# Transformer block: gated recurrence, forget-gate attention and a squared-ReLU MLP

A Trainium2 kernel in raw Bass, and a series of changes to it. Each change is traced through the code, then its result is given.

The kernel runs `project`, `recurrence`, `attention` and `mix_and_mlp`, which hand results on mainly through DRAM tensors. In each, SP moves data by DMA, PE does matmuls and transposes into PSUM, and DVE, ScalarE and Pool do the rest of the arithmetic, every engine with its own instruction stream. In `attention`, each of eight heads has 24 score items. For an item, PE fills `s_ps[s % 2]`, DVE adds the gate row from `cb` and takes a running minimum, and ScalarE applies `Exp` to a row once its last item is scored; transposed blocks of `p` feed the product with the values. Counting semaphores such as `s_ready`, `scored`, `t_ready` and `fin` order the engines, with wait values computed from the head index and the position inside the head.

## The inputs

The reference program's inputs, by name, type and shape:

~~~text
x: float32 [1, 2048, 1024]
lower_bounds: float32 [1, 512]
norm1_w: float32 [1, 1024]
w_in: float32 [1, 1024, 3592]
fox_f_bias: float32 [1, 8]
q_norm_w: float32 [1, 64]
k_norm_w: float32 [1, 64]
hgrn_norm_w: float32 [1, 128]
w_out: float32 [1, 1024, 1024]
norm2_w: float32 [1, 1024]
w_up: float32 [1, 1024, 4096]
w_down: float32 [1, 4096, 1024]
~~~

## The kernel

This version passes the check below. Parts that the changes do not touch are left out, as marked.

~~~python
from contextlib import ExitStack
import concourse.bass as bass
from concourse import mybir
F32 = mybir.dt.float32
F32R = mybir.dt.float32r
ALU = mybir.AluOpType
ACT = mybir.ActivationFunctionType
AX = mybir.AxisListType
P = 128
BANK = 512
S = 2048
DM = 1024
DT = DM // P
TT = S // P
HH = 4
FH = 8
FD = 64
DFF = 4 * DM
EPS = 1e-6
NT = 5
V_, FQ_, FK_, FV_, G_ = range(NT)
class Ring:
    def __init__(self, slots):
        self.slots = slots
    def slot(self, n):
        return n % self.slots
    def landed(self, n):
        return 16 * (n // self.slots + 1)
def wait_alone(eng, sem, value, passed):
    eng.wait_ge(sem, value)
    eng.sem_inc(passed, 1)
def three_pass(nc, out, l_hi, l_lo, r_hi, r_lo, first, last):
    nc.tensor.matmul(out, l_hi, r_hi, start=first, stop=False)
    nc.tensor.matmul(out, l_hi, r_lo, start=False, stop=False)
    return nc.tensor.matmul(out, l_lo, r_hi, start=False, stop=last)
def constants(nc, ctx, inp):
    def sb(name, shape, dt=F32):
        return ctx.enter_context(nc.sbuf_tensor(name, shape, dt))
    c = {
        "ident": sb("ident", [P, P]),
        "neg_half": sb("neg_half", [P, FH]),
        "eps_dm": sb("eps_dm", [P, 1]),
        "eps_fd": sb("eps_fd", [P, FH]),
        "eps_p": sb("eps_p", [P, 1]),
        "lb": sb("lb", [P, HH]),
        "one_minus_lb": sb("one_minus_lb", [P, HH]),
        "ff_logit": sb("ff_logit", [P, TT, FH]),
        "hgrn_w": sb("hgrn_w", [P, P]),
        "qk_w": sb("qk_w", [P, 2, FD]),
    }
    small_in = ctx.enter_context(nc.semaphore("small_in"))
    pool_step = ctx.enter_context(nc.semaphore("const_pool_step"))
    act_step = ctx.enter_context(nc.semaphore("const_act_step"))
    lb_step = ctx.enter_context(nc.semaphore("const_lb_step"))
# ... lines 55 to 57 left out
        def _(sp):
            with nc.allow_non_contiguous_dma(reason="512 values"):
                sp.dma_start(c["lb"][:], inp["lower_bounds"].rearrange("l (h p) -> p (l h)", p=P)).then_inc(small_in, 16)
            sp.dma_start(c["hgrn_w"][:], bcast(inp["hgrn_norm_w"], P)).then_inc(small_in, 16)
            sp.dma_start(c["qk_w"][:, 0, :], bcast(inp["q_norm_w"], FD)).then_inc(small_in, 16)
            sp.dma_start(c["qk_w"][:, 1, :], bcast(inp["k_norm_w"], FD)).then_inc(small_in, 16)
            sp.wait_ge(small_in, 64)
        @block.gpsimd
        def _(pool):
            nc.gpsimd.memset(c["neg_half"][:], -0.5)
            nc.gpsimd.memset(c["eps_dm"][:], DM * EPS)
            nc.gpsimd.memset(c["eps_fd"][:], FD * EPS)
            nc.gpsimd.memset(c["eps_p"][:], P * EPS)
            nc.gpsimd.memset(c["ident"][:], 0.0).then_inc(pool_step, 1)
            pool.wait_ge(pool_step, 1)
            nc.gpsimd.affine_select(out=c["ident"][:], in_=c["ident"][:], compare_op=ALU.not_equal, fill=1.0,
                                    base=0, pattern=[[-1, P]], channel_multiplier=1).then_inc(pool_step, 1)
            pool.wait_ge(pool_step, 2)
        @block.vector
        def _(dve):
            dve.wait_ge(small_in, 64)
            nc.vector.tensor_tensor(lb_work[:, 0, :], c["lb"][:], c["lb"][:], ALU.subtract).then_inc(lb_step, 1)
            nc.vector.tensor_scalar(c["qk_w"][:, 0, :], c["qk_w"][:, 0, :], -1.0, None, ALU.mult)
            nc.vector.tensor_scalar(c["qk_w"][:, 1, :], c["qk_w"][:, 1, :], float(FD) ** 0.5, None, ALU.mult)
            nc.vector.tensor_scalar(c["hgrn_w"][:], c["hgrn_w"][:], float(P) ** 0.5, None, ALU.mult)
            dve.wait_ge(act_step, 1)
            nc.vector.reciprocal(lb_work[:, 2, :], lb_work[:, 1, :]).then_inc(lb_step, 1)
            dve.wait_ge(lb_step, 2)
            nc.vector.tensor_tensor(lb_work[:, 0, :], lb_work[:, 1, :], lb_work[:, 2, :], ALU.mult).then_inc(lb_step, 1)
            dve.wait_ge(lb_step, 3)
            nc.vector.tensor_tensor(c["lb"][:], lb_work[:, 0, :], lb_work[:, 0, :], ALU.subtract).then_inc(lb_step, 1)
            dve.wait_ge(lb_step, 4)
            nc.vector.tensor_scalar(c["one_minus_lb"][:], c["lb"][:], -1.0, 1.0, ALU.mult, ALU.add).then_inc(lb_step, 1)
            dve.wait_ge(lb_step, 5)
        @block.scalar
        def _(act):
            act.wait_ge(lb_step, 1)
            nc.scalar.activation(lb_work[:, 1, :], lb_work[:, 0, :], ACT.Exp).then_inc(act_step, 1)
            act.wait_ge(act_step, 1)
    return c
def bcast(row, n):
    return bass.AP(tensor=row.tensor, offset=row.offset, ap=[[0, P], [1, n]])
def project(nc, ctx, c, inp, tok_out, ch_out):
    NW = 16
    NRAW = 2
    CH = 7
    COLS = [1024, 2048, 2560, 3072, 1536, 0, 512]
    FF = 3584
    raw_ring, x_ring = Ring(NRAW), Ring(2)
    def sem(name):
        return ctx.enter_context(nc.semaphore("p_" + name))
    x_in = [sem(f"x_in{k}") for k in range(2)]
    raw_in = [sem(f"raw_in{k}") for k in range(NRAW)]
    stored = [sem(f"stored{k}") for k in range(4)]
    w1_in, ff_in, squared, rstd_step, scaled, tp_ready = (sem(n) for n in ("w1_in", "ff_in", "squared", "rstd_step", "scaled", "tp_ready"))
    ht_hi_done, ht_lo_done, w_hi_done, w_lo_done, w_used = (sem(n) for n in ("ht_hi", "ht_lo", "w_hi", "w_lo", "w_used"))
    ffw_hi_done, ffw_lo_done, w1_scaled = sem("ffw_hi"), sem("ffw_lo"), sem("w1_scaled")
    acc_ready, banks_free, act_out, summed, qk_rstd, dve_step = (
        sem(n) for n in ("acc_ready", "banks_free", "act_out", "summed", "qk_rstd", "dve_step"))
    with ExitStack() as own:
        def sb(name, shape, dt=F32):
            return own.enter_context(nc.sbuf_tensor("p_" + name, shape, dt))
# ... lines 120 to 129 left out
        acc = own.enter_context(nc.psum_tensor("p_acc", [P, 4, BANK], F32))
        tp = own.enter_context(nc.psum_tensor("p_tp", [P, 4, BANK], F32))
# ... lines 132 to 134 left out
        block = own.enter_context(nc.Block())
        def each_group(eng, body):
            with eng.Fori(0, 3) as i:
                for j in range(4):
                    body(i, j, False)
# ... lines 140 to 148 left out
            def load_x(t, slot):
                sp.dma_start(xt[:, slot, :], x_tiles[t]).then_inc(x_in[slot], 16)
            def load_piece(m):
                ch, d = divmod(m, 8)
                if m >= NRAW:
                    sp.wait_ge(w_lo_done, m - NRAW + 1)
                sp.dma_start(raw[:, m % NRAW, :], w_in[:, d, COLS[ch]:COLS[ch] + BANK]).then_inc(raw_in[m % NRAW], 16)
# ... lines 156 to 228 left out
            def tile_hi(t, slot):
                act.wait_ge(tp_ready, t + 1)
                nc.scalar.copy(ht_hi[:, :, bass.ds(t * P, P)], tpv[:, slot]).then_inc(ht_hi_done, 1)
# ... lines 232 to 267 left out
        def _(dve):
# ... lines 269 to 272 left out
            def tile_lo(t, slot):
                dve.wait_ge(ht_hi_done, t + 1)
                nc.vector.tensor_tensor(ht_lo[:, :, bass.ds(t * P, P)], tpv[:, slot],
                                        ht_hi[:, :, bass.ds(t * P, P)].bitcast(F32), ALU.subtract).then_inc(ht_lo_done, 1)
            dve.sem_inc(banks_free, 4)
            dve.wait_ge(w1_in, 16)
            nc.vector.tensor_scalar(w1[:], w1[:], float(DM) ** 0.5, None, ALU.mult).then_inc(w1_scaled, 1)
# ... lines 280 to 379 left out
LV = 7
UN = BANK // P
def recurrence(nc, ctx, c, tok_in, ch_in, mix_out):
    def sem(name):
        return ctx.enter_context(nc.semaphore("r_" + name))
    q_in, f_in, v_in, g_in = ([sem(f"{n}_in{k}") for k in range(4)] for n in "qfvg")
    stored = [sem(f"stored{k}") for k in range(2)]
    (zeroed, mask_step, masks_done, k_done, lnf_done, b_done, eb_done, d_done, e_done, ql_done, kl_done, a_ready, pm_done,
     asum_step, kdt_ready, kdt_done, kdv_ready, s_done, o_ready, osq_done, orstd, fin) = (sem(n) for n in (
         "zeroed", "mask_step", "masks_done", "k_done", "lnf_done", "b_done", "eb_done", "d_done", "e_done", "ql_done",
         "kl_done", "a_ready", "pm_done", "asum_step", "kdt_ready", "kdt_done", "kdv_ready", "s_done", "o_ready",
         "osq_done", "orstd", "fin"))
    with ExitStack() as own:
        def sb(name, shape, dt=F32):
            return own.enter_context(nc.sbuf_tensor("r_" + name, shape, dt))
        def ps(name, shape):
            return own.enter_context(nc.psum_tensor("r_" + name, shape, F32))
# ... lines 397 to 415 left out
        def halves(ap, lvl):
            w = 64 >> lvl
            return ap.rearrange("p (n two w) -> p n two w", two=2, w=w)
        def each_head(eng, prologue, unit, epilogue):
            prologue()
            with eng.Fori(0, HH - 1) as h:
                for u in range(4):
                    unit(h, u, True)
                epilogue(h)
            for u in range(4):
                unit(HH - 1, u, u < 3)
            epilogue(HH - 1)
        def nxt(h, u, by=1):
            return h + (u + by) // 4, (u + by) % 4
        @block.sync
        def _(sp):
            def load(h, u):
                sp.dma_start(q[:, u, :], ch_in[0, h, :, u * BANK:(u + 1) * BANK]).then_inc(q_in[u], 16)
                sp.dma_start(f[:, u, :], ch_in[1, h, :, u * BANK:(u + 1) * BANK]).then_inc(f_in[u], 16)
                for dst, group, done in ((v, V_, v_in), (g, G_, g_in)):
                    src = tok_in[group, u * UN:(u + 1) * UN, :, bass.ds(h * P, P)].rearrange("t p e -> p t e")
                    sp.dma_start(dst[:, u], src).then_inc(done[u], 16)
            def prologue():
                for u in range(3):
                    load(0, u)
            def unit(h, u, more):
                sp.wait_ge(fin, 16 * h + 4 * u + 4)
                dst = mix_out[u * UN:(u + 1) * UN, :, bass.ds(h * P, P)].rearrange("t p e -> p t e")
                sp.dma_start(dst, mix[:, u % 2]).then_inc(stored[u % 2], 16)
                if more and not (isinstance(h, int) and u > 0):
                    load(*nxt(h, u, 3))
            each_head(sp, prologue, unit, lambda h: None)
            for n in range(2):
                sp.wait_ge(stored[n], 16 * 2 * HH)
        @block.gpsimd
        def _(pool):
            def prologue():
# ... lines 453 to 468 left out
                pool.wait_ge(mask_step, step)
                pool.sem_inc(masks_done, 1)
                pool.wait_ge(zeroed, 1)
                for part in range(4):
# ... lines 473 to 500 left out
            def out_rstd(h, i):
                n = 16 * h + i
                s = slice(i % 2, i % 2 + 1)
                pool.wait_ge(osq_done, n + 1)
                pool.wait_ge(fin, n - 1 if i >= 2 else 16 * h)
                nc.gpsimd.tensor_tensor(ors[:, s], oss[:, s], c["eps_p"][:], ALU.add).then_inc(orstd, 1)
                pool.wait_ge(orstd, 2 * n + 1)
# ... lines 508 to 554 left out
            def prologue():
                for part in range(4):
                    prepare(0, 0, part)
            each_head(act, prologue, unit, lambda h: square_out(h, 15))
        @block.vector
        def _(dve):
# ... lines 561 to 607 left out
            def finish(h, i):
# ... lines 609 to 614 left out
                nc.vector.scalar_tensor_tensor(mix[:, u % 2, ch, :], o_ps[i % 2][:, 0:P], ors[:, i % 2:i % 2 + 1],
                                               g[:, u, ch, :], ALU.mult, ALU.mult).then_inc(fin, 1)
            def unit(h, u, more):
                for part in range(4):
# ... lines 619 to 635 left out
            def epilogue(h):
                finish(h, 14)
                finish(h, 15)
            each_head(dve, prologue, unit, epilogue)
        @block.tensor
        def _(pe):
# ... lines 642 to 652 left out
            def output(h, i):
                n, u, ch = 16 * h + i, i // 4, i % 4
                t = slice(ch * P, ch * P + P)
                if ch == 0:
                    pe.wait_ge(v_in[u], 16 * (h + 1))
                pe.wait_ge(asum_step, 3 * n + 3)
                pe.wait_ge(fin, n - 1 if i >= 2 else 16 * h)
                m = nc.tensor.matmul(o_ps[i % 2][:, 0:P], pm[:, i % 2, 0, :], v[:, u, ch, :], start=True, stop=i == 0)
                if i > 0:
# ... lines 662 to 664 left out
            def unit(h, u, more):
                for part in range(4):
# ... lines 667 to 675 left out
                    if part == 0:
                        pe.wait_ge(v_in[u], 16 * (h + 1))
                    nc.tensor.matmul(kdv_ps[:, 0:P], kdt[:, i % 2, :], v[:, u, part, :], start=True, stop=True).then_inc(kdv_ready, 1)
            each_head(pe, lambda: None, unit, lambda h: output(h, 15))
KB = S // P
QG = KB // 4
SW = 2 * BANK
FAR = 2.0 ** 100
class Head:
    def __init__(self, n, slot, half):
        self.n, self.slot, self.half = n, slot, half
    def next(self):
        return Head(self.n + 1, 1 - self.slot, self.half + self.slot)
    def last(self):
        return Head(self.n - 1, 1 - self.slot, self.half - 1 + self.slot)
S_ITEMS = sum(1 if i * P + P <= SW else 2 for i in range(KB))
T_ITEMS = sum(4 * g + 4 for g in range(QG))
PREP = 8
def head_order(first, last):
    order = []
    for g in range(QG):
        scores = []
        for i in range(4 * g, 4 * g + 4):
            parts = 1 if (i + 1) * P <= SW else 2
            scores += [("score", i, part, part == parts - 1) for part in range(parts)]
        before = g == 0
        tg = (g - 1) % QG
        blocks = [] if before and first else [("block", tg, kb, before) for kb in range(4 * tg + 4)]
        if blocks:
            blocks += [("flush",), ("copy", tg, before)]
        if not last:
            blocks += [("prep", u) for u in {1: range(6), 2: range(6, PREP)}.get(g, ())]
        order.append(("step", g))
        done = 0
        for k, item in enumerate(scores):
            order.append(item)
            upto = len(blocks) * (k + 1) // len(scores)
            order += blocks[done:upto]
            done = upto
        if not (before and first):
            order.append(("fold", tg, before))
    return order
TAIL = [("block", QG - 1, kb, True) for kb in range(KB)] + [("flush",), ("copy", QG - 1, True), ("fold", QG - 1, True)]
def attention(nc, ctx, c, inp, tok_in, cum_dram, mix_out):
    def sem(name):
        return ctx.enter_context(nc.semaphore("a_" + name))
    names = ("bias_in", "gate_dve", "gate_act", "gate_pe", "gate_pool", "cum_stored", "consts_done", "q_in", "k_in", "v_in",
             "s_ready", "scored", "p_ready", "t_ready", "t_hi", "t_lo", "v_hi_done", "v_cut", "pv_done", "o_copied", "o_ready", "fin",
             "recip")
    sems = {n: sem(n) for n in names}
    (bias_in, gate_dve, gate_act, gate_pe, gate_pool, cum_stored, consts_done, q_in, k_in, v_in, s_ready, scored, p_ready,
     t_ready, t_hi, t_lo, v_hi_done, v_cut, pv_done, o_copied, o_ready, fin, recip_done) = (sems[n] for n in names)
    passed_dve, passed_pool, passed_sp = sem("passed_dve"), sem("passed_pool"), sem("passed_sp")
    cb_in = [sem(f"cb_in{n}") for n in range(2)]
    stored = [sem(f"stored{n}") for n in range(2)]
    with ExitStack() as own:
        def sb(name, shape, dt=F32):
            return own.enter_context(nc.sbuf_tensor("a_" + name, shape, dt))
        def ps(name, shape):
            return own.enter_context(nc.psum_tensor("a_" + name, shape, F32))
        kst, q1, q2 = (sb(n, [P, 2, S], F32R) for n in ("kst", "q1", "q2"))
        vcat = sb("vcat", [P, 2, KB, P], F32R)
        cb = sb("cb", [P, 2, S])
        qraw, kraw = (sb(n, [P, KB, 2, FD]) for n in ("qraw", "kraw"))
        vraw = sb("vraw", [P, KB, FD])
        p = sb("p", [P, 2, 4, S])
        pt_hi, pt_lo = sb("pt_hi", [P, 2, BANK], F32R), sb("pt_lo", [P, 2, BANK], F32R)
        ot = sb("ot", [P, BANK])
        stage = sb("stage", [P, 2, KB, FD])
        low = sb("low", [P, KB, 2])
        total, recip = sb("total", [P, QG, 4]), sb("recip", [P, QG, 4])
        ident_r, beyond_r, beyond = sb("ident_r", [P, P], F32R), sb("beyond_r", [P, P], F32R), sb("beyond", [P, P])
        fold = sb("fold", [P, FD])
        bias = sb("bias", [P, FH])
# ... lines 750 to 754 left out
        with nc.Block() as block:
            @block.sync
            def _(sp):
                sp.dma_start(bias[:], bcast(inp["fox_f_bias"], FH)).then_inc(bias_in, 16)
                sp.wait_ge(gate_dve, 8)
                for t in range(TT):
                    sp.dma_start(cum_dram[:, t * P:(t + 1) * P], gz[t * FH:(t + 1) * FH, :]).then_inc(cum_stored, 16)
                sp.wait_ge(cum_stored, 16 * TT)
            @block.gpsimd
            def _(pool):
                nc.gpsimd.iota(gi[:], pattern=[[1, P]], base=0, channel_multiplier=-1).then_inc(gate_pool, 1)
                nc.gpsimd.memset(beyond[:], 0.0).then_inc(gate_pool, 1)
                pool.wait_ge(gate_pool, 2)
                nc.gpsimd.affine_select(out=beyond[:], in_=beyond[:], compare_op=ALU.is_ge, fill=FAR, base=0,
                                        pattern=[[-1, P]], channel_multiplier=1).then_inc(gate_pool, 1)
                pool.wait_ge(consts_done, 2)
                nc.gpsimd.affine_select(out=prefix[:], in_=prefix[:], compare_op=ALU.is_gt, fill=0.0, base=0,
                                        pattern=[[1, P]], channel_multiplier=-1).then_inc(gate_pool, 1)
                pool.wait_ge(gate_pool, 4)
            @block.scalar
            def _(act):
                act.wait_ge(gate_dve, 1)
                nc.scalar.activation(gy[:], gx[:], ACT.Abs).then_inc(gate_act, 1)
                act.wait_ge(gate_act, 1)
                nc.scalar.activation(gy[:], gy[:], ACT.Exp, scale=-1.0).then_inc(gate_act, 1)
                act.wait_ge(gate_act, 2)
                nc.scalar.activation(gy[:], gy[:], ACT.Ln, bias=1.0).then_inc(gate_act, 1)
                act.wait_ge(gate_act, 3)
            @block.vector
            def _(dve):
                xv = gx[:].rearrange("p (t h) -> p t h", h=FH)
                dve.wait_ge(bias_in, 16)
                nc.vector.tensor_tensor(xv, c["ff_logit"][:], bias[:].unsqueeze(1).broadcast_to([P, TT, FH]),
                                        ALU.add).then_inc(gate_dve, 1)
                nc.vector.tensor_copy(ident_r[:], c["ident"][:])
                nc.vector.tensor_tensor(fold[:], c["ident"][:, 0:FD], c["ident"][:, FD:P], ALU.add)
                dve.wait_ge(gate_pool, 1)
                nc.vector.tensor_scalar(gi[:], gi[:], FH - 1, None, ALU.bitwise_and).then_inc(consts_done, 1)
                dve.wait_ge(consts_done, 1)
                nc.vector.tensor_scalar(prefix[:], gi[:], 0.0, None, ALU.is_equal).then_inc(consts_done, 1)
                dve.wait_ge(gate_pool, 3)
                nc.vector.tensor_copy(beyond_r[:], beyond[:])
                dve.wait_ge(gate_act, 3)
                nc.vector.tensor_scalar(gx[:], gx[:], 0.0, None, ALU.min).then_inc(gate_dve, 1)
                dve.wait_ge(gate_dve, 2)
                nc.vector.tensor_tensor(gx[:], gx[:], gy[:], ALU.subtract).then_inc(gate_dve, 1)
                nc.vector.memset(gz[:], 1.0).then_inc(gate_dve, 1)
                dve.wait_ge(gate_pe, 1)
                dve.wait_ge(gate_dve, 4)
                nc.vector.tensor_tensor_scan(gy[:], gz[:], t_ps[0][:, 0:P], 0.0, ALU.mult, ALU.add).then_inc(gate_dve, 1)
                dve.wait_ge(gate_pe, 2)
                dve.wait_ge(gate_dve, 5)
                nc.vector.tensor_copy(gx[:, 0:1], t_ps[1][:, 0:1]).then_inc(gate_dve, 1)
                dve.wait_ge(gate_dve, 6)
                nc.vector.tensor_scalar(gz[:], gy[:], gx[:, 0:1], None, ALU.add).then_inc(gate_dve, 2)
                dve.wait_ge(gate_dve, 8)
            @block.tensor
            def _(pe):
                pe.wait_ge(gate_dve, 3)
                nc.tensor.transpose(t_ps[0][:, 0:P], gx[:], c["ident"][:]).then_inc(gate_pe, 1)
                pe.wait_ge(gate_dve, 5)
                pe.wait_ge(gate_pool, 4)
                nc.tensor.matmul(t_ps[1][:, 0:1], prefix[:], gy[:, P - 1:P], start=True, stop=True).then_inc(gate_pe, 1)
        block = own_block.enter_context(nc.Block())
        def bases(h):
            first = isinstance(h.n, int) and h.n == 0
            return (S_ITEMS * h.n, PREP if first else (T_ITEMS + PREP) * h.n - PREP,
                    0 if first else T_ITEMS * h.n - KB, 0 if first else QG * h.n - 1)
        def each_head(eng, prologue, run):
            prologue()
            run(Head(0, 0, 0), head_order(True, False), bases(Head(0, 0, 0)))
            with eng.Fori(0, (FH - 2) // 2) as m:
                for h in (Head(2 * m + 1, 1, m), Head(2 * m + 2, 0, m + 1)):
                    run(h, head_order(False, False), bases(h))
            h = Head(FH - 1, 1, FH // 2 - 1)
            run(h, head_order(False, True), bases(h))
            end = Head(FH, 0, FH // 2)
            run(end, TAIL, (S_ITEMS * FH, (T_ITEMS + PREP) * FH - KB, T_ITEMS * FH - KB, QG * FH - 1))
        def owner(h, before):
            return h.last() if before else h
        def tile_parts(i):
            n = (i + 1) * P
            return [min(SW, n - at) for at in range(0, n, SW)]
        def last_item(i):
            return sum(len(tile_parts(k)) for k in range(i + 1))
        @block.sync
        def _(sp):
            def load(h):
                for dst, group, done in ((kraw[:, :, 0, :], FK_, k_in), (kraw[:, :, 1, :], FK_, k_in),
                                         (qraw[:, :, 0, :], FQ_, q_in), (qraw[:, :, 1, :], FQ_, q_in), (vraw[:], FV_, v_in)):
                    sp.dma_start(dst, tok_in[group, :, :, bass.ds(h.n * FD, FD)].rearrange("t p e -> p t e")).then_inc(done, 16)
                row = cum_dram[bass.ds(h.n, 1), :].partition_broadcast(P)
                sp.dma_start(cb[:, h.slot:h.slot + 1, :], row).then_inc(cb_in[h.slot], 16)
            def run(h, order, at):
                n_s, n_t, n_pv, n_f = at
                if order is not TAIL and not (isinstance(h.n, int) and h.n == FH - 1):
                    wait_alone(sp, t_ready, n_t, passed_sp)
                    wait_alone(sp, v_cut, h.n + 1, passed_sp)
                    wait_alone(sp, scored, n_s, passed_sp)
                    load(h.next())
                if not (isinstance(h.n, int) and h.n == 0):
                    b = h.last()
                    wait_alone(sp, fin, QG * h.n, passed_sp)
                    sp.dma_start(mix_out[:, :, bass.ds(b.n * FD + FH * FD, FD)].rearrange("t p e -> p t e"),
                                 stage[:, b.slot]).then_inc(stored[b.slot], 16)
            each_head(sp, lambda: load(Head(0, 0, 0)), run)
            for n in range(2):
                sp.wait_ge(stored[n], 16 * FH // 2)
        @block.gpsimd
        def _(pool):
            def cut_v(h):
                wait_alone(pool, v_in, 16 * (h.n + 1), passed_pool)
                v_hi, v_lo = vcat[:, h.slot, :, 0:FD], vcat[:, h.slot, :, FD:P]
                nc.gpsimd.tensor_copy(v_hi, vraw[:]).then_inc(v_hi_done, 1)
                pool.wait_ge(v_hi_done, h.n + 1)
                nc.gpsimd.tensor_tensor(v_lo, vraw[:], v_hi.bitcast(F32), ALU.subtract).then_inc(v_cut, 1)
            def run(h, order, at):
                if order is not TAIL and not (isinstance(h.n, int) and h.n == FH - 1):
                    pool.wait_ge(pv_done, T_ITEMS * h.n)
                    cut_v(h.next())
            each_head(pool, lambda: cut_v(Head(0, 0, 0)), run)
        @block.scalar
        def _(act):
            def prep(h, u, r, t):
                act.wait_ge(t_ready, t + 1)
                dst = (kst, q1)[u % 2][:, h.slot, u // 2 * BANK:(u // 2 + 1) * BANK]
                nc.scalar.copy(dst, t_ps[r % 2][:]).then_inc(t_hi, 1)
            def run(h, order, at):
                n_s, n_t, n_pv, n_f = at
                r = pv = folds = 0
                for item in order:
                    kind = item[0]
                    if kind == "step" and not (isinstance(h.n, int) and h.n == 0):
                        act.wait_ge(fin, QG * h.n + item[1] - QG + 1)
                    elif kind == "score" and item[3]:
                        i = item[1]
                        act.wait_ge(scored, n_s + last_item(i))
                        row = p[:, i // 4 % 2, i % 4, 0:(i + 1) * P]
                        nc.scalar.activation(row, row, ACT.Exp, scale=-1.0, bias=low[:, i, len(tile_parts(i)) - 1:len(tile_parts(i))],
                                             accum_out=total[:, i // 4, i % 4:i % 4 + 1]).then_inc(p_ready, 1)
                    elif kind == "prep":
                        prep(h.next(), item[1], r, n_t + r)
                        r += 1
                    elif kind == "block":
                        _, g, kb, before = item
                        j0 = max(0, kb - 4 * g) * P
                        act.wait_ge(t_ready, n_t + r + 1)
                        if not (isinstance(h.n, int) and h.n == 0 and pv < 2):
                            act.wait_ge(pv_done, n_pv + pv - 1)
                        nc.scalar.copy(pt_hi[:, pv % 2, j0:], t_ps[r % 2][:, j0:]).then_inc(t_hi, 1)
                        r, pv = r + 1, pv + 1
                    elif kind == "copy":
                        act.wait_ge(pv_done, n_pv + pv)
                        act.wait_ge(o_ready, n_f + folds)
                        nc.scalar.copy(ot[:], o_ps[:]).then_inc(o_copied, 1)
                        folds += 1
            def prologue():
                for u in range(PREP):
                    prep(Head(0, 0, 0), u, u, u)
            each_head(act, prologue, run)
        @block.vector
        def _(dve):
            def prep(h, u, r, t):
                dve.wait_ge(t_hi, t + 1)
                cols = slice(u // 2 * BANK, (u // 2 + 1) * BANK)
                if u % 2 == 0:
                    dst = src = kst[FD:P, h.slot, cols]
                    bank = t_ps[r % 2][FD:P, :]
                else:
                    dst, src, bank = q2[:, h.slot, cols], q1[:, h.slot, cols], t_ps[r % 2][:]
                nc.vector.tensor_tensor(dst, bank, src.bitcast(F32), ALU.subtract).then_inc(t_lo, 1)
            def run(h, order, at):
                n_s, n_t, n_pv, n_f = at
                r = pv = folds = s = 0
                for item in order:
                    kind = item[0]
                    if kind == "step":
                        dve.wait_ge(t_ready, n_t + r)
                        if item[1] == 0:
                            dve.wait_ge(cb_in[h.slot], 16 * (h.half + 1))
                    elif kind == "score":
                        _, i, part, ends = item
                        at0, w = part * SW, tile_parts(i)[part]
                        start = FAR
                        if part:
                            dve.wait_ge(scored, n_s + s)
                            start = low[:, i, 0:1]
                        wait_alone(dve, s_ready, n_s + s + 1, passed_dve)
                        nc.vector.tensor_tensor_reduce(out=p[:, i // 4 % 2, i % 4, at0:at0 + w], in0=s_ps[s % 2][:, 0:w],
                                                       in1=cb[:, h.slot, at0:at0 + w], scale=1.0, scalar=start,
                                                       op0=ALU.add, op1=ALU.min,
                                                       accum_out=low[:, i, part:part + 1]).then_inc(scored, 1)
                        s += 1
                    elif kind == "prep":
                        prep(h.next(), item[1], r, n_t + r)
                        r += 1
                    elif kind == "block":
                        _, g, kb, before = item
                        j0 = max(0, kb - 4 * g) * P
                        dve.wait_ge(t_hi, n_t + r + 1)
                        nc.vector.tensor_tensor(pt_lo[:, pv % 2, j0:], t_ps[r % 2][:, j0:], pt_hi[:, pv % 2, j0:].bitcast(F32),
                                                ALU.subtract).then_inc(t_lo, 1)
                        r, pv = r + 1, pv + 1
                    elif kind == "fold":
                        _, g, before = item
                        o = owner(h, before)
                        dve.wait_ge(p_ready, KB * o.n + 4 * g + 4)
                        nc.vector.reciprocal(recip[:, g, :], total[:, g, :]).then_inc(recip_done, 1)
                        dve.wait_ge(recip_done, n_f + folds + 1)
                        dve.wait_ge(o_ready, n_f + folds + 1)
                        if g == 0:
                            dve.wait_ge(stored[o.slot], 16 * o.half)
                        nc.vector.tensor_tensor(stage[:, o.slot, 4 * g:4 * g + 4, :], fold_ps[:],
                                                recip[:, g, :].unsqueeze(2).broadcast_to([P, 4, FD]), ALU.mult).then_inc(fin, 1)
                        folds += 1
            def prologue():
                for u in range(PREP):
                    prep(Head(0, 0, 0), u, u, u)
            each_head(dve, prologue, run)
        @block.tensor
        def _(pe):
            def prep(h, u, r, t):
# ... lines 977 to 981 left out
                for k in range(4):
                    m = nc.tensor.transpose(t_ps[r % 2][:, k * P:(k + 1) * P],
                                            raw[:, u // 2 * 4 + k].rearrange("p two e -> p (two e)"), c["ident"][:])
                m.then_inc(t_ready, 1)
            def run(h, order, at):
                n_s, n_t, n_pv, n_f = at
                r = pv = folds = s = 0
                due = []
                def product():
# ... lines 991 to 993 left out
                    if kb == 0:
                        pe.wait_ge(v_cut, o.n + 1)
                        pe.wait_ge(o_copied, n_f + folds)
                    pe.wait_ge(t_lo, n_t + unit + 1)
                    for part in (pt_hi, pt_lo):
                        m = nc.tensor.matmul(o_ps[:, j0:], vcat[:, o.slot, kb, :], part[:, n % 2, j0:],
                                             start=kb == 0 and part is pt_hi, stop=kb == 4 * g + 3 and part is pt_lo)
                    m.then_inc(pv_done, 1)
                for item in order:
                    kind = item[0]
                    if kind == "score":
                        _, i, part, ends = item
                        at0, w = part * SW, tile_parts(i)[part]
                        if not (isinstance(h.n, int) and h.n == 0 and s < 2):
                            pe.wait_ge(scored, n_s + s - 1)
                        if i == 0:
                            pe.wait_ge(t_lo, n_t)
                        tile = slice(i * P, (i + 1) * P)
                        for b in range(0, w, BANK):
# ... lines 1013 to 1017 left out
                            m = nc.tensor.matmul(out, q2[:, h.slot, tile], keys, start=False, stop=True)
                        m.then_inc(s_ready, 1)
                        s += 1
                    elif kind == "prep":
                        prep(h.next(), item[1], r, n_t + r)
                        r += 1
                    elif kind == "block":
                        _, g, kb, before = item
                        o = owner(h, before)
                        if kb == 0:
                            pe.wait_ge(p_ready, KB * o.n + 4 * g + 4)
                        pe.wait_ge(t_lo, n_t + r - 1)
                        for j in range(max(0, kb - 4 * g), 4):
                            m = nc.tensor.transpose(t_ps[r % 2][:, j * P:(j + 1) * P],
                                                    p[:, g % 2, j, kb * P:(kb + 1) * P], c["ident"][:])
                        m.then_inc(t_ready, 1)
                        if due:
                            product()
# ... lines 1036 to 1039 left out
                    elif kind == "fold":
                        pe.wait_ge(o_copied, n_f + folds + 1)
                        pe.wait_ge(fin, n_f + folds)
                        for j in range(4):
                            m = nc.tensor.matmul(fold_ps[:, j, :], ot[:, j * P:(j + 1) * P], fold[:], start=True, stop=True)
                        m.then_inc(o_ready, 1)
                        folds += 1
            def prologue():
                for u in range(PREP):
                    prep(Head(0, 0, 0), u, u, u)
            each_head(pe, prologue, run)
HT = TT // 2
FC = DFF // BANK
FT = BANK // P
CW = DM // BANK
def mix_and_mlp(nc, ctx, c, inp, mix_in, out):
    NRAW = 4
    PIECES = 16 + FC * 16
    ADDS = CW * HT * (1 + FC)
    UPS, DOWNS = 8 * FC, CW * HT * FC
    def sem(name):
        return ctx.enter_context(nc.semaphore("m_" + name))
    names = ("w2_in", "out_stored", "w_hi_done", "w_lo_done", "mix_t", "mt_hi_done", "mt_lo_done", "o_ready", "added",
             "squared", "rstd_step", "scaled", "h_t", "ht_hi_done", "ht_lo_done", "up_ready", "relu_done", "sq_done",
             "u_hi_done", "u_lo_done", "down_ready", "w2_scaled")
    (w2_in, out_stored, w_hi_done, w_lo_done, mix_t, mt_hi_done, mt_lo_done, o_ready, added, squared, rstd_step, scaled,
     h_t, ht_hi_done, ht_lo_done, up_ready, relu_done, sq_done, u_hi_done, u_lo_done, down_ready, w2_scaled) = (sem(n) for n in names)
    mix_in_done = [sem(f"mix_in{k}") for k in range(2)]
    raw_in = [sem(f"raw_in{k}") for k in range(NRAW)]
    x_in = [sem(f"x_in{k}") for k in range(HT)]
    with ExitStack() as own:
        def sb(name, shape, dt=F32):
            return own.enter_context(nc.sbuf_tensor("m_" + name, shape, dt))
# ... lines 1073 to 1084 left out
        up_ps = own.enter_context(nc.psum_tensor("m_up", [P, 4, BANK], F32))
        down_ps = own.enter_context(nc.psum_tensor("m_down", [P, 4, BANK], F32))
        mtp = down_ps[:, 0:2, :].rearrange("p b (d t) -> p (b d) t", t=P)
        htp = down_ps[:, 2:4, :].rearrange("p b (d t) -> p (b d) t", t=P)
        w_out = inp["w_out"].rearrange("l (d p) n -> p (l d) n", p=P)
        w_up = inp["w_up"].rearrange("l (d p) n -> p (l d) n", p=P)
        w_down = inp["w_down"].rearrange("l (f p) n -> p (l f) n", p=P)
        x_tiles = inp["x"].rearrange("b (t p) d -> (b t) p d", p=P)
        out_tiles = out.rearrange("b (t p) d -> (b t) p d", p=P)
        block = own.enter_context(nc.Block())
        def each_chunk(eng, body):
            with eng.Fori(0, FC - 1) as f:
                body(f, False)
            body(FC - 1, True)
        def out_piece(m):
            return divmod(m, DT)
        @block.sync
        def _(sp):
            def load_piece(m, src, r):
                if not (isinstance(m, int) and m < NRAW):
                    sp.wait_ge(w_lo_done, m - NRAW + 1)
                sp.dma_start(raw[:, r, :], src).then_inc(raw_in[r], 16)
            def load_w_out(half, m):
                k, d = out_piece(m)
                load_piece(PIECES * half + m, w_out[:, d, k * BANK:(k + 1) * BANK], m % NRAW)
            def load_mix(half, t):
                n = HT * half + t
                if n >= 2:
                    sp.wait_ge(mix_t, n - 1)
                sp.dma_start(mixr[:, t % 2, :], mix_in[n]).then_inc(mix_in_done[t % 2], 16)
            load_mix(0, 0)
            sp.dma_start(w2[:], bcast(inp["norm2_w"], DM)).then_inc(w2_in, 16)
            for m in range(8):
                load_w_out(0, m)
            load_mix(0, 1)
            for half in range(2):
                base = PIECES * half
                for m in range(8, 16):
                    load_w_out(half, m)
                for t in range(HT):
                    if half:
                        sp.wait_ge(out_stored, 16 * HT)
                    sp.dma_start(acc[:, t, :], x_tiles[HT * half + t]).then_inc(x_in[t], 16)
# ... lines 1128 to 1150 left out
        def _(pool):
            def cut_lo(m, s, r):
                pool.wait_ge(w_hi_done, m + 1)
                nc.gpsimd.tensor_tensor(w_lo[:, s, :], raw[:, r, :], w_hi[:, s, :].bitcast(F32), ALU.subtract).then_inc(w_lo_done, 1)
            def tile_rstd(n):
                s = slice(n % 2, n % 2 + 1)
                pool.wait_ge(squared, 2 * n + 2)
                nc.gpsimd.tensor_tensor(rstd[:, s], ss[:, n % 2, 0:1], ss[:, n % 2, 1:2], ALU.add).then_inc(rstd_step, 1)
                pool.wait_ge(rstd_step, 3 * n + 1)
                nc.gpsimd.tensor_tensor(rstd[:, s], rstd[:, s], c["eps_dm"][:], ALU.add).then_inc(rstd_step, 1)
                pool.wait_ge(rstd_step, 3 * n + 2)
                nc.gpsimd.tensor_tensor(rstd[:, s], rstd[:, s], c["neg_half"][:, 0:1], ALU.pow).then_inc(rstd_step, 1)
            for m in range(8):
                cut_lo(m, m, m % NRAW)
            for half in range(2):
                base = PIECES * half
                for m in range(8, 16):
                    cut_lo(base + m, m, m % NRAW)
                for t in range(HT):
                    tile_rstd(HT * half + t)
                for d in range(DT):
                    cut_lo(base + 16 + d, d, d % NRAW)
                def chunk(f, last):
                    for k in range(8):
                        pool.wait_ge(relu_done, UPS * half + 8 * f + k + 1)
                        nc.gpsimd.tensor_tensor(relu[:, k % 2, :], relu[:, k % 2, :], relu[:, k % 2, :], ALU.mult).then_inc(sq_done, 1)
                        cut_lo(base + 24 + 16 * f + k, 8 + k, k % NRAW)
                    for d in range(DT if not (last and half) else 0):
                        cut_lo(base + 32 + 16 * f + d, d, d % NRAW)
                each_chunk(pool, chunk)
# ... lines 1181 to 1238 left out
        def _(dve):
# ... lines 1240 to 1249 left out
            def scale_tile(half, t):
# ... lines 1251 to 1253 left out
                nc.vector.scalar_tensor_tensor(h2[:], acc[:, t, :], rstd[:, t % 2:t % 2 + 1], w2[:],
                                               ALU.mult, ALU.mult).then_inc(scaled, 1)
            dve.wait_ge(w2_in, 16)
            nc.vector.tensor_scalar(w2[:], w2[:], float(DM) ** 0.5, None, ALU.mult).then_inc(w2_scaled, 1)
            dve.wait_ge(w2_scaled, 1)
# ... lines 1259 to 1349 left out
def build(nc, inp, out):
    with ExitStack() as ctx:
        c = constants(nc, ctx, inp)
        tok = nc.dram_tensor("tok_major", (NT, TT, P, BANK), F32, kind="Internal").ap()
        chan = nc.dram_tensor("chan_major", (2, HH, P, S), F32, kind="Internal").ap()
        cum = nc.dram_tensor("cum_gates", (FH, S), F32, kind="Internal").ap()
        mix = nc.dram_tensor("mixed", (TT, P, DM), F32, kind="Internal").ap()
# ... lines 1357 to 1360 left out
_INS = ["x", "lower_bounds", "norm1_w", "w_in", "fox_f_bias", "q_norm_w", "k_norm_w", "hgrn_norm_w", "w_out",
        "norm2_w", "w_up", "w_down"]
def kernel(**inputs):
# ... lines 1364 to 1368 left out
    for name in _INS:
        a = _np.ascontiguousarray(inputs[name])
        arrays[f"in_{name}"] = a
        args[name] = nc.dram_tensor(f"in_{name}", a.shape, mybir.dt.from_np(a.dtype), kind="ExternalInput").ap()
    out = nc.dram_tensor("out_0", (1, S, DM), F32, kind="ExternalOutput").ap()
# ... lines 1374 to 1377 left out
~~~

## The check

Each version is built for the chip and then run in the instruction-level simulator with its race detector on. The run must end, and the outputs must be finite and agree with the reference within bounds. A version can fail by a data race (a PSUM bank conflict among them), a semaphore race, a deadlock, NaN or inf, wrong values, a read of memory that it has not written, or a refusal by the build. The simulator fills memory that was never written with NaN and refuses most reads of bytes that still belong to an earlier tile.

## Change 1, to the kernel above

~~~diff
--- before.py
+++ after.py
@@ -725,7 +725,6 @@
     sems = {n: sem(n) for n in names}
     (bias_in, gate_dve, gate_act, gate_pe, gate_pool, cum_stored, consts_done, q_in, k_in, v_in, s_ready, scored, p_ready,
      t_ready, t_hi, t_lo, v_hi_done, v_cut, pv_done, o_copied, o_ready, fin, recip_done) = (sems[n] for n in names)
-    passed_dve, passed_pool, passed_sp = sem("passed_dve"), sem("passed_pool"), sem("passed_sp")
     cb_in = [sem(f"cb_in{n}") for n in range(2)]
     stored = [sem(f"stored{n}") for n in range(2)]
     with ExitStack() as own:
@@ -848,13 +847,15 @@
             def run(h, order, at):
                 n_s, n_t, n_pv, n_f = at
                 if order is not TAIL and not (isinstance(h.n, int) and h.n == FH - 1):
-                    wait_alone(sp, t_ready, n_t, passed_sp)
-                    wait_alone(sp, v_cut, h.n + 1, passed_sp)
-                    wait_alone(sp, scored, n_s, passed_sp)
+                    sp.wait_ge(t_ready, n_t)
+                    sp.wait_ge(v_cut, h.n + 1)
+                    sp.wait_ge(scored, n_s)
+                    sp.wait_ge(bias_in, 16)
                     load(h.next())
                 if not (isinstance(h.n, int) and h.n == 0):
                     b = h.last()
-                    wait_alone(sp, fin, QG * h.n, passed_sp)
+                    sp.wait_ge(fin, QG * h.n)
+                    sp.wait_ge(bias_in, 16)
                     sp.dma_start(mix_out[:, :, bass.ds(b.n * FD + FH * FD, FD)].rearrange("t p e -> p t e"),
                                  stage[:, b.slot]).then_inc(stored[b.slot], 16)
             each_head(sp, lambda: load(Head(0, 0, 0)), run)
@@ -863,8 +864,9 @@
         @block.gpsimd
         def _(pool):
             def cut_v(h):
-                wait_alone(pool, v_in, 16 * (h.n + 1), passed_pool)
+                pool.wait_ge(v_in, 16 * (h.n + 1))
                 v_hi, v_lo = vcat[:, h.slot, :, 0:FD], vcat[:, h.slot, :, FD:P]
+                pool.wait_ge(gate_pool, 4)
                 nc.gpsimd.tensor_copy(v_hi, vraw[:]).then_inc(v_hi_done, 1)
                 pool.wait_ge(v_hi_done, h.n + 1)
                 nc.gpsimd.tensor_tensor(v_lo, vraw[:], v_hi.bitcast(F32), ALU.subtract).then_inc(v_cut, 1)
@@ -935,11 +937,12 @@
                     elif kind == "score":
                         _, i, part, ends = item
                         at0, w = part * SW, tile_parts(i)[part]
+                        dve.wait_ge(gate_pool, 4)
+                        dve.wait_ge(s_ready, n_s + s + 1)
                         start = FAR
                         if part:
                             dve.wait_ge(scored, n_s + s)
                             start = low[:, i, 0:1]
-                        wait_alone(dve, s_ready, n_s + s + 1, passed_dve)
                         nc.vector.tensor_tensor_reduce(out=p[:, i // 4 % 2, i % 4, at0:at0 + w], in0=s_ps[s % 2][:, 0:w],
                                                        in1=cb[:, h.slot, at0:at0 + w], scale=1.0, scalar=start,
                                                        op0=ALU.add, op1=ALU.min,
@@ -1103,6 +1106,7 @@
             def load_piece(m, src, r):
                 if not (isinstance(m, int) and m < NRAW):
                     sp.wait_ge(w_lo_done, m - NRAW + 1)
+                    sp.wait_ge(w2_in, 16)
                 sp.dma_start(raw[:, r, :], src).then_inc(raw_in[r], 16)
             def load_w_out(half, m):
                 k, d = out_piece(m)
~~~

The change drops `wait_alone` and the `passed_*` semaphores from `attention` for plain `wait_ge` calls, adds waits on `bias_in`, `gate_pool` and `w2_in`, and moves the `s_ready` wait ahead of the `scored` wait. Two things are to be checked: whether every added wait names a count its semaphore reaches and keeps, and whether each replaced wait still holds the DMA or compute instruction it guarded.

`bias_in` gets 16 from the one DMA into `bias`. SP leaves the gate block behind `sp.wait_ge(gate_dve, 8)`, and DVE's first `gate_dve` count stands behind `dve.wait_ge(bias_in, 16)`. `gate_pool` gets four increments, and Pool ends that block on `pool.wait_ge(gate_pool, 4)`. The DMA into `w2` is issued before the first `load_w_out`, and piece m = 4 is the first to wait for its 16. No printed line lowers these three, so every added wait is met.

`eng.sem_inc(passed, 1)` raised counts that no printed line waits on. The values for `t_ready`, `v_cut`, `scored` and `fin` are unchanged and precede their DMAs; the Trainium skill's page "DMA: Bandwidth & Descriptors" states that such waits happen on the issuing sequencer before dispatch. `v_in` still precedes Pool's copy of `vraw`. DVE still waits for `s_ready` at n_s + s + 1. Of `scored`, PE needs only n_s + s - 1 to post that, and DVE's preceding reductions supply it, so the swapped order closes no circle. Each guarded instruction stays held.

Verdict: it passes the check.

Result: the version passed the check.

## Change 2, to the kernel above

~~~diff
--- before.py
+++ after.py
@@ -939,7 +939,6 @@
                         if part:
                             dve.wait_ge(scored, n_s + s)
                             start = low[:, i, 0:1]
-                        wait_alone(dve, s_ready, n_s + s + 1, passed_dve)
                         nc.vector.tensor_tensor_reduce(out=p[:, i // 4 % 2, i % 4, at0:at0 + w], in0=s_ps[s % 2][:, 0:w],
                                                        in1=cb[:, h.slot, at0:at0 + w], scale=1.0, scalar=start,
                                                        op0=ALU.add, op1=ALU.min,
~~~

The change deletes the vector engine's wait on `s_ready` ahead of the `tensor_tensor_reduce` in the score step. Two things are to be checked: whether PE's rewrite of `s_ps[s % 2]` follows the reduction that read its previous contents, and whether each reduction's read of `s_ps[s % 2]` is ordered after the matmuls that fill it.

PE's score item s stands behind `pe.wait_ge(scored, n_s + s - 1)`. Each reduction adds one to `scored`, so that count covers reductions 0 to s - 2 of the head, and s - 2 is the last that read slot s % 2. Items 0 and 1 of head 0 skip the wait and have no predecessor. PE's rewrite follows the read.

`m.then_inc(s_ready, 1)` is PE's signal that an item is in PSUM, and no printed line waits on it any more. Head 0 opens with `("step", 0)` and score 0. There DVE waits for `t_ready` at 8, which the prologue's transposes give, and for `cb_in[0]` at 16, a DMA. The `scored` wait sits under `if part:` and counts DVE's own reductions.

PE starts item 0 behind `pe.wait_ge(t_lo, n_t)`, and DVE posts the eighth `t_lo` with its last prologue `prep`. DVE's next compute instruction is the reduction, so it reads `s_ps[0][:, 0:128]` with nothing holding it until the matmuls finish, and `attention` has not written those bytes.

Verdict: it reads memory that it has not written, or goes out of bounds.

Result: the version read memory that it had not written, or went out of bounds.

~~~text
RuntimeError: Attempt to read data for psum tensor a_s0 (id: 9) accessed memory that's potentially conflicting with
  - r_a0 (line 396, 
~~~

## Change 3, on top of change 1

This one passes the check and is taken as given; later changes start from it.

~~~diff
--- before.py
+++ after.py
@@ -26,9 +26,6 @@
         return n % self.slots
     def landed(self, n):
         return 16 * (n // self.slots + 1)
-def wait_alone(eng, sem, value, passed):
-    eng.wait_ge(sem, value)
-    eng.sem_inc(passed, 1)
 def three_pass(nc, out, l_hi, l_lo, r_hi, r_lo, first, last):
     nc.tensor.matmul(out, l_hi, r_hi, start=first, stop=False)
     nc.tensor.matmul(out, l_hi, r_lo, start=False, stop=False)
~~~

## Change 4, on top of change 3

~~~diff
--- before.py
+++ after.py
@@ -934,8 +934,6 @@
                     elif kind == "score":
                         _, i, part, ends = item
                         at0, w = part * SW, tile_parts(i)[part]
-                        dve.wait_ge(gate_pool, 4)
-                        dve.wait_ge(s_ready, n_s + s + 1)
                         start = FAR
                         if part:
                             dve.wait_ge(scored, n_s + s)
~~~

The change deletes the vector engine's waits on `gate_pool` and `s_ready` at the head of the score step. Two things are to be checked: whether the reduction reads `s_ps[s % 2]` only after PE's matmuls into it have finished, and whether what `gate_pool` covered is ordered by another wait wherever the vector engine relies on it.

PE ends each score item with `m.then_inc(s_ready, 1)`. In the version it starts from, `dve.wait_ge(s_ready, n_s + s + 1)` is the only printed wait on that semaphore, and the diff deletes it. Head 0 opens with `("step", 0)` and four score items with no block or prep among them. The step asks for `t_ready` at 8, given by the prologue's transposes, and `cb_in[0]` at 16, given by a DMA. Tile 0 has one part, so `if part:` adds no wait.

DVE's eighth prologue `prep` posts the `t_lo` count that PE's `pe.wait_ge(t_lo, n_t)` needs before item 0. The Trainium skill's page "Trainium Architecture — The Big Picture" says engines synchronize only through semaphores, and none now links these matmuls to the reduction. It reads `s_ps[0][:, 0:128]` before `attention` has written it.

`gate_pool` at 4 covers `gi`, `beyond` and `prefix`. DVE waits for 1 and 3 before reading the first two, and `dve.wait_ge(gate_pe, 2)` follows PE's own wait for 4. That place holds; the first does not.

Verdict: it reads memory that it has not written, or goes out of bounds.

Result: the version read memory that it had not written, or went out of bounds.

~~~text
RuntimeError: Attempt to read data for psum tensor a_s0 (id: 9) accessed memory that's potentially conflicting with
  - r_a0 (line 393, 
~~~
